# A change to a kernel

A Trainium2 kernel in Tile. Each change is traced through the code before it is run; then its result is given, and at the end why.

## The inputs

From the reference program:

~~~python
D_MODEL = 1024
BATCH = 1
SEQ = 512
DEPTH = 1
GRID_W = 64
CTX_LEN = 256
N_MIX_GROUPS = 4
D_GROUP = D_MODEL // N_MIX_GROUPS
D_MIX = N_MIX_GROUPS * D_GROUP
A_HEADS = 4
A_QK = 32
A_V = D_GROUP // A_HEADS
Q_BLOCK = 128
ROPE_BASE = 10000.0
B_HEADS = 4
B_DIM = D_GROUP // B_HEADS
WIN_R = 8
WIN_C = 16
POOL_SIZES = (2, 4, 8, 16)
POOL_CH = D_GROUP // len(POOL_SIZES)
HY_CH = D_GROUP
HY_ORDER = 2
HY_SHORT = 3
HY_BANDS = 16
HY_EMB = 1 + 2 * HY_BANDS
HY_HIDDEN = 64
HY_SIN_FREQ = 1.0
HY_MIN_DECAY = math.log(1e-2) / 1.5
HY_MAX_DECAY = math.log(1e-2) / 0.3
D_IN = 2 * A_HEADS * 2 * A_QK + A_HEADS * A_V + 3 * B_HEADS * B_DIM + D_GROUP + (HY_ORDER + 1) * HY_CH
N_EXPERTS = 16
N_EXPERT_GROUPS = 4
TOPK_GROUPS = 1
TOP_K = 2
D_EXPERT = 512
EPS = 1e-6
kernel_name = 'hybrid_diffusion_parallel_heads_moe'
F32 = jnp.float32
_drawn_inputs = setup_inputs
def setup_inputs(seed: int = 0) -> dict:
    key = jax.random.key(seed)
    ks = iter(jax.random.split(key, 40))
    def nrm(shape, s):
        return s * jax.random.normal(next(ks), shape, F32)
    return {
        'x': nrm((BATCH, SEQ, D_MODEL), 1.0),
        'c': nrm((BATCH, D_MODEL), 1.0),
        'ctx': nrm((BATCH, CTX_LEN, D_MODEL), 1.0),
        'c_ctx': nrm((D_MODEL,), 1.0),
        'norm1_g': 1.0 + nrm((DEPTH, D_MODEL), 0.1),
        'norm2_g': 1.0 + nrm((DEPTH, D_MODEL), 0.1),
        'ada_w': nrm((DEPTH, D_MODEL, 6 * D_MODEL), 0.5 * D_MODEL ** -0.5),
        'ada_b': nrm((DEPTH, 6 * D_MODEL), 0.02),
        'w_in': nrm((DEPTH, D_MODEL, D_IN), D_MODEL ** -0.5),
        'w_out': nrm((DEPTH, D_MIX, D_MODEL), D_MIX ** -0.5),
        'a_lambda': nrm((DEPTH, 4, A_QK), 0.1),
        'a_subln_g': 1.0 + nrm((DEPTH, A_V), 0.1),
        'b_rpb': nrm((DEPTH, B_HEADS, 2 * WIN_R - 1, 2 * WIN_C - 1), 0.1),
        'pool_w': nrm((DEPTH, len(POOL_SIZES), POOL_CH, POOL_CH), POOL_CH ** -0.5),
        'pool_scale': 1.0 + nrm((DEPTH, D_GROUP), 0.1),
        'hy_short_w': nrm((DEPTH, HY_SHORT, (HY_ORDER + 1) * HY_CH), 0.5),
        'hy_short_b': nrm((DEPTH, (HY_ORDER + 1) * HY_CH), 0.02),
        'hy_f_w1': nrm((DEPTH, HY_EMB, HY_HIDDEN), HY_EMB ** -0.5),
        'hy_f_b1': nrm((DEPTH, HY_HIDDEN), 0.1),
        'hy_f_w2': nrm((DEPTH, HY_HIDDEN, HY_HIDDEN), HY_HIDDEN ** -0.5),
        'hy_f_b2': nrm((DEPTH, HY_HIDDEN), 0.1),
        'hy_f_w3': nrm((DEPTH, HY_HIDDEN, HY_ORDER * 2 * HY_CH), HY_HIDDEN ** -0.5),
        'hy_f_b3': nrm((DEPTH, HY_ORDER * 2 * HY_CH), 0.1),
        'hy_skip': nrm((DEPTH, HY_ORDER, HY_CH), 0.5),
        'router_w': nrm((D_MODEL, N_EXPERTS), D_MODEL ** -0.5),
        'router_b': nrm((N_EXPERTS,), 0.01),
        'moe_w1': nrm((DEPTH, N_EXPERTS, D_MODEL, D_EXPERT), D_MODEL ** -0.5),
        'moe_w3': nrm((DEPTH, N_EXPERTS, D_MODEL, D_EXPERT), D_MODEL ** -0.5),
        'moe_w2': nrm((DEPTH, N_EXPERTS, D_EXPERT, D_MODEL), D_EXPERT ** -0.5),
        'final_g': 1.0 + nrm((D_MODEL,), 0.1),
    }
def setup_inputs(seed=0):
    import zlib
    import numpy as np
    out = dict(_drawn_inputs(seed))
    spreads = {}
    factors = {'a_lambda': 8.0, 'b_rpb': 32.416, 'a_subln_g': 3.203, 'pool_scale': 3.227}
    for name, (base, spread) in spreads.items():
        noise = np.random.default_rng([zlib.crc32(name.encode()), seed]).standard_normal(out[name].shape)
        drawn = base * np.exp(spread * noise) if base else spread * noise
        out[name] = jnp.asarray(drawn.astype(out[name].dtype))
    for name, factor in factors.items():
        out[name] = (out[name] * factor).astype(out[name].dtype)
    return out
~~~

## The kernel

This version passes the check below. Parts that the changes do not touch are left out, as marked.

~~~python
import math
from contextlib import ExitStack
import concourse.bass as bass
import concourse.tile as tile
from concourse import mybir
from concourse._compat import with_exitstack
F32 = mybir.dt.float32
F32R = mybir.dt.float32r
I32 = mybir.dt.int32
AF = mybir.ActivationFunctionType
ALU = mybir.AluOpType
AX = mybir.AxisListType
PSUM = bass.MemoryType.PSUM
# ... lines 14 to 41 left out
def tile_hybrid_block(ctx, tc, ins, out):
    nc = tc.nc
    V, A, G, T, SY = nc.vector, nc.scalar, nc.gpsimd, nc.tensor, nc.sync
    def open_pool(name, side=None, space=None):
        st = ExitStack()
        kw = {"space": space} if space is not None else {"reuse_waits": "tile"}
        if side is not None:
            kw["side"] = side
        return st.enter_context(tc.tile_pool(name=name, bufs=1, **kw)), st
    def classes(pool, *sizes):
        def get(shape, dt, name, bufs=None):
            n = 4 * math.prod(shape[1:])
            for size, cnt in sizes:
                if n <= size:
                    return pool.tile(shape, dt, tag=f"c{size}", name=name, bufs=cnt)
            raise ValueError(name)
        return get
    def f(ap):
        return ap.bitcast(F32)
    def split(hi, lo, src, eng=None):
        A.copy(hi, src)
        (eng or V).tensor_sub(lo, src, f(hi))
    def mm3(ps, a, b, start, stop):
        T.matmul(ps, a[0], b[0], start=start, stop=False)
        T.matmul(ps, a[0], b[1], start=False, stop=False)
        T.matmul(ps, a[1], b[0], start=False, stop=stop)
# ... lines 68 to 71 left out
    wsp, _s = open_pool("wsp", "left")
    ctx.enter_context(_s)
    dr = ctx.enter_context(tc.tile_pool(name="dr", bufs=1, space=DRAM))
    NRAW, NWH = 2, 2
    class Weights:
# ... lines 77 to 86 left out
        def split(self, upto):
            for i in range(len(self.hi), min(upto, len(self.srcs))):
                self.load(i + 1)
                if not self.srcs[i][1]:
                    self.hi[i] = None
                    continue
                hi = wsp.tile([128, 2048], F32R, tag="wh", name="wh", bufs=NWH)
                lo = wsp.tile([128, 2048], F32R, tag="wl", name="wl", bufs=NWH)
                if len(self.srcs[i]) > 2:
                    self.srcs[i][2](self.raw[i])
                split(hi, lo, self.raw[i], self.srcs[i][1])
                self.hi[i] = [hi, lo]
# ... lines 99 to 101 left out
        def get(self, i):
            self.load(i + 1 + self.ahead)
            self.split(i + 1)
            if self.hi[i] is None:
                return self.raw[i]
            return self.hi[i]
    def behind(ins, first, sync=True):
        kind = mybir.DependencyClass.Sync if sync else mybir.DependencyClass.NoSync
        tc.add_manual_dep(ins.ins, first.ins.name, mybir.DependencyInfo(kind, mybir.DependencyReason.DATA),
                          reason="load order")
# ... lines 112 to 180 left out
        A.activation(dst, ssq, AF.Sqrt, scale=1.0 / n, bias=epsb)
        V.reciprocal(dst, dst)
    def load_x(src, nt, first=None):
        xs = []
        for j in range(nt):
# ... lines 186 to 189 left out
            xs.append(t)
        return xs
    def norm_x(xs):
        nt = len(xs)
        rs = t1.tile([128, nt], F32, name=f"rs{nt}")
        for j in range(nt):
            s1 = t1.tile([128, 1024], F32, tag="xsq", name="xsq", bufs=1)
# ... lines 197 to 216 left out
    def sine(dst, p, bias):
        u = fw([64, 512], F32, "su")
        k = fw([64, 512], F32, "sk")
        V.tensor_scalar(u, p, bias, None, op0=ALU.add)
        V.tensor_scalar(k, u, TWO_PI_INV, MAGIC, op0=ALU.mult, op1=ALU.add)
        V.tensor_scalar(k, k, MAGIC, None, op0=ALU.subtract)
# ... lines 223 to 226 left out
        A.activation(dst, u, AF.Sin)
    def filters():
        p = xbank("f1", (64, 512))
        T.matmul(p, w1s, zt, start=True, stop=True)
# ... lines 231 to 235 left out
        T.matmul(p, w2s[:, 0:64], h1, start=True, stop=True)
# ... lines 237 to 240 left out
        for n in range(2):
            hh = fw([128, 4, 2, 256], F32, "hh")
            sqs = fw([128, 2, 256], F32, "sqs")
            for j in range(4):
                p = xbank("f3")
                T.matmul(p, h2[:, j * 128:(j + 1) * 128], w3s[:, n * 512:(n + 1) * 512], start=True, stop=True)
# ... lines 247 to 252 left out
                if n == 0 and j in (1, 2):
                    for q in range(2):
                        behind(G.dma_start(dftf[j - 1][q], ins["dftf"][:, j - 1, q]), W1.ld[LD_D])
# ... lines 256 to 258 left out
            for nm, op in (("s", ALU.add), ("d", ALU.subtract)):
                t = fw([128, 4, 256], F32, "hsd")
                (G if nm == "s" else V).tensor_tensor(t, hh[:, :, 0, :], hh[:, :, 1, :], op=op)
                split(hsp[nm][0], hsp[nm][1], t)
            yield 1
            ss = xbank("ss", (128, 256))
            for dd in range(2):
                T.matmul(ss, ones, sqs[:, dd, :], start=(dd == 0), stop=(dd == 1))
# ... lines 267 to 270 left out
            for ft in range(2):
                fwd = dftf[ft]
                pk = []
                for m in range(4):
                    p = xbank("fk", (128, 256))
# ... lines 276 to 279 left out
                    if m % 2 == 0:
                        t2 = fw([128, 2, 256], F32, "fk")
                        pk.append(t2)
# ... lines 283 to 295 left out
    split(s4[:, :, 0:2], s4[:, :, 2:4], sl)
    pm = pst.tile([128, 16, 4], F32, tag="t", name="pm", bufs=4)
# ... lines 298 to 300 left out
    def ada1():
        for c in range(8):
            t = W1.next()
            w = [hslot(c % 3 * 2 + q, [128, 2048], f"ad{q}") for q in range(2)]
            A.copy(w[0], t)
            for eng, cs_ in ((V, slice(0, ADC[c])), (G, slice(ADC[c], 2048))):
                if cs_.start < cs_.stop:
                    eng.tensor_sub(w[1][:, cs_], t[:, cs_], f(w[0][:, cs_]))
            wv = [t_.rearrange("p (k n) -> p k n", k=8) for t_ in w]
            p = jbank("ad", (4, 256))
            for k in range(8):
                for q in range(2):
                    T.matmul(p, s4[:, k, :], wv[q][:, k, :], start=(k == 0 and q == 0), stop=(k == 7 and q == 1))
            r = t1.tile([4, 256], F32, tag="adr", name="adr", bufs=1)
            A.copy(r, p)
            for m in range(2):
                T.transpose(pm[:, c * 2 + m, :], r[:, m * 128:(m + 1) * 128], ident[0:4, 0:4])
# ... lines 318 to 322 left out
    def modulate(xs, vi):
        nt = len(xs)
        n = nt * 128
        for k in range(8):
            p = tbank("xt")
            for j in range(nt):
                T.transpose(p[:, j * 128:(j + 1) * 128], xs[j][:, k * 128:(k + 1) * 128], ident)
            hf = t1.tile([128, 512], F32, tag="hf", name="hf", bufs=2)
            if vi == 0:
                hi, lo = hT[0][k // 4][:, k % 4, :], hT[1][k // 4][:, k % 4, :]
            else:
                hi, lo = hC[0][:, k, :], hC[1][:, k, :]
            A.activation(hi, p[:, :n], AF.Identity, scale=m1[:, k, vi:vi + 1], bias=md[:, k, vi:vi + 1])
            V.tensor_scalar(hf[:, :n], p[:, :n], m1[:, k, vi:vi + 1], md[:, k, vi:vi + 1], op0=ALU.mult, op1=ALU.add)
            (G if k % 2 else V).tensor_sub(lo, hf[:, :n], f(hi))
# ... lines 338 to 346 left out
    W1.split(9)
# ... lines 348 to 351 left out
    def ada_acc(get, i):
        acc = get([128, 1024], F32, "acc") if get else htp.tile([128, 1024], F32, tag="acc", name="acc", bufs=1)
# ... lines 354 to 361 left out
    def ada_fin(i, acc):
        for q in range(2):
            p = jbank("mr", (1, 512))
            T.matmul(p, ones[:, 0:1], acc[:, q * 512:(q + 1) * 512], start=True, stop=True)
            V.tensor_copy(acc[0:1, q * 512:(q + 1) * 512], p)
        A.dma_start(rowd[i:i + 1, :], acc[0:1, :])
        if i in (1, 2):
            p = jbank("rcol", (128, 8))
            for k in range(8):
                T.transpose(p[:, k:k + 1], acc[0:1, k * 128:(k + 1) * 128], ident[0:1, 0:1])
# ... lines 372 to 376 left out
    srcs, at = [(ins["w_in"][GS[0]], G)], {GS[0]: 0}
    for g, nx in zip(GS, GS[1:] + (None,)):
        if nx is not None:
            at[nx] = len(srcs)
            srcs.append((ins["w_in"][nx], G))
        ada_at[g] = [ada_seq.pop(0) for _ in range(ADA_N.get(g, 0))]
        for i, c in ada_at[g]:
            at[i, c] = len(srcs)
            srcs.append((ins["ada2"][i, c], None))
    rest = [(i, c) for i, c in ada_seq]
    for i, c in rest:
        at[i, c] = len(srcs)
        srcs.append((ins["ada2"][i, c], None))
# ... lines 390 to 404 left out
    def mid(g, get):
        k = GS.index(g) + 1
        flush()
        if k < len(GS):
            W2.split(at[GS[k]] + 1)
        for i, c in ada_at[g]:
# ... lines 411 to 414 left out
            if c == 3:
                fins.append((i, acc_of[i]))
# ... lines 417 to 419 left out
    def proj_T(g, with_ctx, use, get=None):
        w = proj_w(g)
        for m in range(2):
            pl = jbank("pl")
            for k in range(8):
                mm3(pl, [t[:, k, m * 128:(m + 1) * 128] for t in w], [hT[q][k // 4][:, k % 4, :] for q in range(2)],
# ... lines 426 to 436 left out
            if m == 0:
                if g == 9:
                    W2.split(1)
                else:
                    mid(g, get)
            use(m, pl, pc)
# ... lines 443 to 456 left out
    def put_mix(get, kt_, src):
        if kt_ // 2 in mixt:
            m = mixt[kt_ // 2]
            split(m[:, 0, kt_ % 2], m[:, 1, kt_ % 2], src)
            return
        put.append(kt_)
        t = get([128, 2, 512], F32R, "mx")
        split(t[:, 0], t[:, 1], src)
# ... lines 465 to 473 left out
    def short_conv(u, g, m, pl):
        hb = pw([128, 512], F32, "hb")
        A.copy(hb.rearrange("p (r c) -> p c r", r=8), pl.rearrange("p (c r) -> p c r", r=8))
        ct = g * 2 + m
        A.activation(u, hb, AF.Identity, scale=shw[:, 6 + ct:7 + ct], bias=shb[:, ct:ct + 1])
# ... lines 479 to 481 left out
    def tr_time(u):
        p = sbank("ut")
        uu = u.rearrange("p (s q) -> p s q", q=2)
        for j in range(4):
            T.transpose(p[:, j * 128:(j + 1) * 128], uu[:, (j % 2) * 128:(j % 2) * 128 + 128, j // 2], ident)
        return p.rearrange("p (j c) -> p j c", j=4)
    def use_v(m, pl, pc):
        u = pw([128, 512], F32, "hu")
        short_conv(u, 2, m, pl)
        p = tr_time(u)
        split(vt[:, 0, :, m * 128:(m + 1) * 128], vt[:, 1, :, m * 128:(m + 1) * 128], p)
    def use_x1(m, pl, pc):
        u = pw([128, 512], F32, "hu")
        short_conv(u, 0, m, pl)
        p = tr_time(u)
        A.copy(x1T[:, :, m * 128:(m + 1) * 128], p)
    def use_x2(m, pl, pc):
        short_conv(x2c[:, m, :], 1, m, pl)
# ... lines 500 to 504 left out
    def spectra(n, src, ys, n0, n1):
        for ft in range(2):
# ... lines 507 to 511 left out
            for par, pp in ((0, pe), (1, po)):
                for cs in range(2):
                    for st in range(2):
                        mm3(pp[:, cs * 256:(cs + 1) * 256],
                            [w[:, st, cs * 2 + par, :] for w in fwd],
                            [src[:, q, par * 2 + st, :] for q in range(2)], st == 0, st == 1)
            es = hw([128, 512], F32, "es")
            A.copy(es, pe)
# ... lines 520 to 543 left out
            split(y[:, 0], y[:, 1], t)
            ys.append(y)
            if ft == 1:
                yield n1 - n1 // 2
    def hyconv():
        ys = []
        yield from spectra(0, vt, ys, 4, 8)
        zt2 = hw([128, 2, 4, 256], F32R, "zt2")
        for par in range(2):
            p = xbank("pz")
            gi = dfti[par]
            for st in range(2):
                for ft in range(2):
                    for cs in range(2):
                        mm3(p[:, st * 256:(st + 1) * 256],
                            [gi[q][:, ft, cs, st * 128:(st + 1) * 128] for q in range(2)],
                            [ys[ft][:, q, par * 2 + cs, :] for q in range(2)],
                            ft == 0 and cs == 0, ft == 1 and cs == 1)
            z = hw([128, 2, 256], F32, "zz")
            V.tensor_mul(z, p.rearrange("p (s c) -> p s c", s=2), x1T[:, par * 2:par * 2 + 2, :])
            split(zt2[:, 0, par * 2:par * 2 + 2, :], zt2[:, 1, par * 2:par * 2 + 2, :], z)
            yield 1 if par == 0 else 4
        ys = []
        yield from spectra(1, zt2, ys, 4, 8)
        for m in range(2):
            p = xbank("py")
            for par in range(2):
                for ft in range(2):
                    for cs in range(2):
                        mm3(p[:, par * 256:(par + 1) * 256],
                            [ys[ft][:, q, par * 2 + cs, m * 128:(m + 1) * 128] for q in range(2)],
                            [dfti[par][q][:, ft, cs, :] for q in range(2)],
                            ft == 0 and cs == 0, ft == 1 and cs == 1)
# ... lines 577 to 592 left out
    def use_aqk(dst, rope, scale=1.0):
        def use(m, pl, pc):
            q = pw([128, 512], F32, "aq")
            A.activation(q, pl, AF.Copy, scale=scale)
            p = sbank("rp")
            T.matmul(p, rotp, q, start=True, stop=True)
# ... lines 599 to 603 left out
            split(qs[:, 0, :512], qs[:, 1, :512], q)
            n = 512
            if pc is not None:
                split(qs[:, 0, 512:], qs[:, 1, 512:], pc)
                n = 768
            for i in range(2):
                SY.dma_start(dst[i, m * 128:(m + 1) * 128, :], f(qs[:, i, :n]))
        return use
    def put_v(dst, get):
        def use(j, p):
            t = get([128, 256], F32, "bvs")
            (A.copy if j % 2 else V.tensor_copy)(t, p)
            SY.dma_start(dst[j * 128:(j + 1) * 128, :], t)
# ... lines 617 to 633 left out
    gb["g1"] = rb_.tile([128, 1024], F32, tag="gb", name="g1b", bufs=1)
# ... lines 635 to 640 left out
    def attnA():
        avs = aw([128, 6, 256], F32, "av")
        SY.dma_start(avs, avd.rearrange("(j p) c -> p j c", p=128))
        tiles = [(h, qt) for h in range(4) for qt in range(4)]
        qk, ss, st = {}, {}, {}
        def load(h):
            qs = aw([96, 2, 512], F32R, "qst")
            ks = aw([96, 2, 768], F32R, "kst")
            for cmp in range(2):
                r0 = h * 64 + cmp * 32
                for i, (qi, ki) in enumerate(((0, 0), (1, 0), (0, 1))):
# ... lines 652 to 654 left out
        def scores(h, qt, cmp):
            qs, ks = qk[h]
            s = pss.tile([128, 1024], F32, tag="s", name="s", bufs=2)
            q = qs[:, cmp, qt * 128:(qt + 1) * 128]
            T.matmul(s[:, 0:512], q, ks[:, cmp, 0:512], start=True, stop=True)
            T.matmul(s[:, 512:768], q, ks[:, cmp, 512:768], start=True, stop=True)
            ss[h, qt, cmp] = s
        def av(h, qp, aT):
            po = xbank("poA", (128, 256))
            for c in range(6):
                T.matmul(po, avs[:, c, (h // 2) * 128:(h // 2 + 1) * 128], aT[:, c, :], start=(c == 0), stop=(c == 5))
            rr = slice((h % 2) * 64, (h % 2) * 64 + 64)
            A.copy(st["os"][rr, qp * 256:(qp + 1) * 256], po[rr, :])
        def soft(ti, h, qt):
            if qt == 0 and h + 1 < 4:
                load(h + 1)
            ml = cst.tile([128, 4], F32, tag="ml", name="ml", bufs=6)
# ... lines 672 to 688 left out
        def outp(h, qt):
# ... lines 690 to 696 left out
            for g in range(2):
                n = 4 if g == 0 else 2
                p = xbank("tA", (128, n * 128))
                for i in range(n):
                    c = g * 4 + i
                    T.transpose(p[:, i * 128:(i + 1) * 128], a[:, c * 128:(c + 1) * 128], ident)
                (A.copy if g == 0 else V.tensor_copy)(aT[:, g * 4:g * 4 + n, qq * 128:qq * 128 + 128],
# ... lines 704 to 709 left out
            if qt == 3 and h % 2 == 1:
# ... lines 711 to 715 left out
                T.matmul(p, bone, o2, start=True, stop=True)
# ... lines 717 to 726 left out
        for ti, (h, qt) in enumerate(tiles):
# ... lines 728 to 733 left out
    def spill_b(m, shape, name, dst):
        if m == 0:
            near[name] = rb_.tile(shape, F32R, tag="rb", name=name + "0", bufs=NRB)
            return near[name], lambda: None
        t = pw(shape, F32R, name)
        return t, lambda: A.dma_start(dst, f(t[:]))
    def use_bk(m, pl, pc):
        t, put = spill_b(m, [128, 2, 768], "bk", bkd)
        split(t[:, 0, :512], t[:, 1, :512], pl)
        split(t[:, 0, 512:], t[:, 1, 512:], pc)
        put()
    def use_bq(m, pl, pc):
        q = pw([128, 512], F32, "bq")
        A.activation(q, pl, AF.Copy, scale=-0.125)
        t, put = spill_b(m, [128, 2, 512], "bq", bqd)
        split(t[:, 0], t[:, 1], q)
# ... lines 750 to 755 left out
    def use_pool(m, pl, pc):
# ... lines 757 to 760 left out
        A.copy(ub[:, PAD:PAD + 512].rearrange("p (r c) -> p c r", r=8), pl.rearrange("p (c r) -> p c r", r=8))
# ... lines 762 to 776 left out
        def fin():
            p = jbank("pp")
            T.matmul(p, pwt[:, m, :], sm, start=True, stop=True)
# ... lines 780 to 783 left out
        late.append(fin)
# ... lines 785 to 788 left out
    def projB():
        yield from proj_T(4, True, use_bk, pw)
        yield from proj_T(6, False, use_pool, pw)
        for i, _ in enumerate(proj_N(5, put_v(bvd, pw), pw)):
# ... lines 793 to 801 left out
    def attnB():
# ... lines 803 to 807 left out
        for g in range(2):
            mixt[g] = rel["r2"].tile([128, 2, 2, 512], F32R, tag="r2", name=f"mix{g}", bufs=NR2)
# ... lines 810 to 813 left out
        def bw(shape, dt, name, n):
            return bp_.tile(shape, dt, tag=name, name=name, bufs=n)
# ... lines 816 to 820 left out
        tiles = [(h, qt) for h in range(4) for qt in range(4)]
        ld, sB, st = {}, {}, {}
        def load(hp):
# ... lines 824 to 830 left out
            cs_ = slice(hp * 128, hp * 128 + 128)
            SY.dma_start(bv, bvd[:, cs_].rearrange("(j p) c -> p j c", p=128))
            SY.dma_start(bvx, bvd[64:448, cs_].rearrange("(j p) c -> p j c", p=128))
# ... lines 834 to 838 left out
        def scores(h, qt):
            bq, bk, _, _ = ld[h // 2]
            rr = slice((h % 2) * 64, (h % 2) * 64 + 64)
# ... lines 842 to 851 left out
        for ti, (h, qt) in enumerate(tiles):
# ... lines 853 to 862 left out
            ml = cst.tile([128, 4], F32, tag="ml", name="ml", bufs=6)
            V.tensor_sub(e[:, :256], p[:, :256], bias[:, qt, :])
            A.copy(e[:, 256:], p[:, 256:])
# ... lines 866 to 873 left out
            if rest and ti >= R0 and ti % RK == 0:
# ... lines 875 to 878 left out
                if not rest:
                    fins.append((i, acc_of[i]))
# ... lines 881 to 885 left out
            for i in range(4):
                T.transpose(p[:, i * 128:(i + 1) * 128], e[:, i * 128:(i + 1) * 128], ident)
            (A.copy if ti % 2 else V.tensor_copy)(eT[:, :, qq * 128:qq * 128 + 128],
                                                  p.rearrange("p (c q) -> p c q", q=128))
            if qq == 1:
# ... lines 891 to 893 left out
                for i in range(2):
                    T.matmul(po, bv[:, 4 + i, :], eT[:, 2 + i, :], start=(i == 0), stop=False)
                for q2 in range(2):
                    qt_ = qp * 2 + q2
                    for i in range(2):
                        vv_ = bv[:, (0 if qt_ == 0 else 2) + i, :] if qt_ in (0, 3) else bvx[:, qt_ - 1 + i, :]
                        T.matmul(po[:, q2 * 128:(q2 + 1) * 128], vv_, eT[:, i, q2 * 128:(q2 + 1) * 128], start=False,
                                 stop=(q2 == 1 and i == 1))
                rr = slice((h % 2) * 64, (h % 2) * 64 + 64)
                A.copy(st["os"][rr, qp * 256:(qp + 1) * 256], po[rr, :])
# ... lines 904 to 928 left out
    def wo_unit(w, half, j, kh, ks):
        p = psb.tile([128, 512], F32, tag="w", name="pw", bufs=4)
# ... lines 931 to 937 left out
    def wout1():
# ... lines 939 to 952 left out
        for half in range(2):
            w2.append(W2.next())
# ... lines 955 to 960 left out
    for i, _ in enumerate(fillB):
# ... lines 962 to 983 left out
    T.matmul(p, ones, rsum, start=True, stop=True)
    A.copy(b16, p)
# ... lines 986 to 988 left out
    V.scalar_tensor_tensor(sc2b, sc2b, 1.0, n2b, op0=ALU.add, op1=ALU.mult)
    plT = {}
    def rlogit(j, half):
        p = psb.tile([128, 512], F32, tag="w", name="tH", bufs=4)
        for i in range(4):
            k = half * 4 + i
            T.transpose(p[:, i * 128:(i + 1) * 128], xl[j][:, k * 128:(k + 1) * 128], ident)
        ht = we([128, 4, 128], F32, "htr")
        A.copy(ht, p.rearrange("p (c q) -> p c q", q=128))
        if half == 0:
            plT[j] = jbank("plT", (16, 128))
        for i in range(4):
            k = half * 4 + i
            T.matmul(plT[j], rw2[:, k, :], ht[:, i, :], start=(k == 0), stop=(k == 7))
    put_h = {}
    def rnorm(j):
# ... lines 1005 to 1007 left out
        A.activation(s1, xv, AF.Square, accum_out=r)
        rstd_of(r, r, 1024.0)
        lt = we([16, 128], F32, "lt")
        A.copy(lt, plT[j])
        p = xbank("pl2", (128, 16))
        T.transpose(p, lt, ident[0:16, 0:16])
# ... lines 1014 to 1016 left out
        for n in range(2):
            cs_ = slice(n * 512, n * 512 + 512)
            V.scalar_tensor_tensor(hl[:, cs_], xv[:, cs_], r, sc2b[:, cs_], op0=ALU.mult, op1=ALU.mult)
            G.tensor_add(hl[:, cs_], hl[:, cs_], sh2b[:, cs_])
# ... lines 1021 to 1024 left out
    for n, (j, half) in enumerate(units):
# ... lines 1026 to 1038 left out
    MB = {"ohp": ("x", 4), "xTs": ("x", 4), "xT0": ("x", 4), "xT1": ("x", 4), "ysb": ("y", 2), "yhi": ("x", 4), "ylo": ("x", 4), "hsum": ("hsum", 1),
          "hs": ("hs", 2), "hxs": ("hx", 2), "hx0": ("hx", 2), "hx1": ("hx", 2)}
    def mp(shape, dt, name):
        tag, n = MB[name]
        return mo_.tile(shape, dt, tag=tag, name=name, bufs=n)
    def small(shape, name, dt=F32):
# ... lines 1045 to 1049 left out
    V.tensor_reduce(mx, lg, axis=AX.X, op=ALU.max)
    sco = small([128, 4, 16], "r_sc")
    V.tensor_tensor(sco, lg, mx.to_broadcast([128, 4, 16]), op=ALU.subtract)
    last_act = A.activation(sco, sco, AF.Exp)
    behind(put_h[3](), last_act, False)
    wp_s.close()
    V.tensor_reduce(mx, sco, axis=AX.X, op=ALU.add)
    V.reciprocal(mx, mx)
    V.tensor_tensor(sco, sco, mx.to_broadcast([128, 4, 16]), op=ALU.mult)
    sel = small([128, 4, 16], "r_sel")
    V.tensor_tensor(sel, sco, b4(rbias), op=ALU.add)
# ... lines 1061 to 1066 left out
    V.tensor_reduce(fl(gs), pr, axis=AX.X, op=ALU.max)
    def ranks(dst, src, n, nm):
# ... lines 1069 to 1074 left out
        V.tensor_reduce(dst, t.rearrange("p n m a b -> p (n m) (a b)"), axis=AX.X, op=ALU.add)
# ... lines 1076 to 1088 left out
    T.matmul(pc_, ones, fl(M), start=True, stop=True)
    pp_ = xbank("ppos", (128, 64))
    T.matmul(pp_, ltri, fl(M), start=True, stop=True)
# ... lines 1092 to 1095 left out
    V.scalar_tensor_tensor(key, cnt, 16.0, ekey, op0=ALU.mult, op1=ALU.add)
# ... lines 1097 to 1100 left out
    V.tensor_reduce(rk, cmp_, axis=AX.X, op=ALU.add)
# ... lines 1102 to 1129 left out
        V.tensor_scalar(q_, sk, MAGIC, None, op0=ALU.add)
        V.tensor_scalar(q_, q_, MAGIC, None, op0=ALU.subtract)
# ... lines 1132 to 1141 left out
    def lookup(p, ohp, oht, msk, val, k4, after=None, vafter=None):
# ... lines 1143 to 1145 left out
        if vafter is not None:
            behind(o, vafter, False)
        for i in range(k4.start, k4.stop):
            m = T.matmul(fl(p), ohp[:, i, :], oht[:, i].rearrange("p a b -> p (a b)"), start=(i == 0), stop=(i == 7))
            if after is not None:
                behind(m, after, False)
# ... lines 1152 to 1155 left out
    ohp = mp([128, 8, 128], F32R, "ohp")
# ... lines 1157 to 1159 left out
    halves = (slice(0, 4), slice(4, 8))
# ... lines 1161 to 1164 left out
    V.tensor_scalar(ids, pid, OOB, None, op0=ALU.add)
    NXG = 2
    order = [0, 1, 8, 9, 2, 10, 3, 11, 4, 12, 5, 13, 6, 7, 14, 15]
    tiles = []
    for s in order:
        for q in range(2 if ND_LO <= s < ND_LO + ND else 1):
            col = s + q + (s > ND_LO) + (s > ND_LO + 1)
            tiles.append((s, q, s >= NE - NSM or (s == ND_LO + 1 and q == 1), col))
# ... lines 1173 to 1178 left out
        return G.indirect_dma_start(out=xg[0:rows], out_offset=None, in_=hld[:, :],
                                    in_offset=bass.IndirectOffsetOnAxis(ap=tab["ids"][0:rows, 0, tix:tix + 1], axis=0),
                                    bounds_check=511, oob_is_err=False)
    for i in range(NXG):
        gin = gather(xgs[i], tiles[i][3], rows_of(i))
    gate = small([128, 2, 4], "r_gate")
    tt = small([128, 2, 4, 16], "r_tt")
    behind(V.tensor_tensor(tt, oh, sco[:, None].to_broadcast([128, 2, 4, 16]), op=ALU.mult), crit, False)
    V.tensor_reduce(gate, tt, axis=AX.X, op=ALU.add)
# ... lines 1188 to 1201 left out
    A.copy(gsl, pgt[:, 0, :])
    gsl_op = V.tensor_add(gsl, gsl, pgt[:, 1, :])
    tab["gsl"] = gsl
    behind(V.tensor_tensor(cmp_, rk[:, None, :].to_broadcast([128, 16, 16]),
# ... lines 1206 to 1208 left out
    V.tensor_reduce(eos, cmp_, axis=AX.X, op=ALU.add)
    eosi = small([128, 16], "r_eosi", I32)
    behind(G.tensor_copy(eosi, eos), gin, False)
    cap = small([128, 16], "r_cap")
    behind(V.tensor_scalar(cap, un, -64.0, None, op0=ALU.mult), crit, False)
# ... lines 1214 to 1216 left out
    V.tensor_scalar(nx, cd, 0.5, None, op0=ALU.is_gt)
    for th in (128.5, 256.5):
        V.scalar_tensor_tensor(nx, cd, th, nx, op0=ALU.is_gt, op1=ALU.add)
# ... lines 1220 to 1222 left out
    V.tensor_tensor_scan(xi, nx, zz, 0.0, op0=ALU.add, op1=ALU.add)
# ... lines 1224 to 1226 left out
    psm, psm_s = open_pool("psm", None, PSUM)
# ... lines 1228 to 1231 left out
    def ring_tile(name):
        pool, tag, n = ring[rot[0] % len(ring)]
        rot[0] += 1
        return pool.tile([128, 2048], F32, tag=tag, name=name, bufs=n)
    mw = ins["moe_w"]
    mwr = mw.rearrange("e c p n -> (e c p) n")
    g2b = rb_.tile([128, 1024], F32, tag="gb", name="g2b", bufs=1)
    SY.dma_start(g2b, rowd[3].partition_broadcast(128))
    def x_prep(xg, get, small=False):
# ... lines 1241 to 1244 left out
        r = 64 if small else 128
        for g in range(2):
            p = psm.tile([128, 4, r], F32, tag="tp", name="tpx", bufs=2)
            for i in range(4):
                k = g * 4 + i
                T.transpose(p[:, i, :], xg[0:r, k * 128:(k + 1) * 128], ident[0:r, 0:r])
            k4 = slice(g * 4, g * 4 + 4)
            if small:
                split(xT[:, k4, 0, :], xT[:, k4, 1, :], p)
            else:
                split(xT[0][:, k4, :], xT[1][:, k4, :], p)
# ... lines 1256 to 1261 stand in the diff
            return T.matmul(ps, x[:, k, :], w[1], start=False, stop=stop)
        else:
            mm3(ps, [t[:, k, :] for t in x], w, start, stop)
    def up(st, c, w):
        if c == 0:
            tag, n = st.get("pt", ("h", 2))
            st["ph"] = psm.tile([128, 2, 512], F32, tag=tag, name="h", bufs=n)
        wv = [t_.rearrange("p (k n) -> p k n", k=4) for t_ in w]
        for i in range(4):
            k = (c // 2) * 4 + i
            mm(st, st["ph"][:, c % 2, :], st["xT"], k, [v[:, i, :] for v in wv], k == 0, k == 7)
    def act(st, tix, get):
        ph = st["ph"]
        r = 128
        if st["small"]:
            r = 64
            sb = get([64, 2, 512], F32, "hsum")
            A.copy(sb, ph[64:128])
# ... lines 1280 to 1282 left out
        A.activation(hs, ph[:, 0], AF.Silu)
        V.scalar_tensor_tensor(hs, hs, tab["gsl"][0:r, tix:tix + 1], ph[:, 1], op0=ALU.mult, op1=ALU.mult)
        st["hs"] = hs
    def act_t(st, get):
        r = 64 if st["small"] else 128
        p = psm.tile([128, 4, r], F32, tag="tp", name="tph", bufs=2)
        for i in range(4):
            T.transpose(p[:, i, :], st["hs"][:, i * 128:(i + 1) * 128], ident[0:r, 0:r])
        if st["small"]:
            hx = get([128, 4, 2, 64], F32R, "hxs")
            split(hx[:, :, 0, :], hx[:, :, 1, :], p)
            st["hx"] = hx.rearrange("p k a b -> p k (a b)")
        else:
# ... lines 1296 to 1320 stand in the diff
            if st["small"]:
                A.copy(ysb[:, cs_], pf[64:128, cs_])
                V.tensor_add(ysb[:, cs_], pf[0:64, cs_], ysb[:, cs_])
                V.tensor_mul(ysb[:, cs_], ysb[:, cs_], g2b[0:64, cs_])
            else:
                V.tensor_mul(ysb[:, cs_], pf[:, cs_], g2b[:, cs_])
        G.indirect_dma_start(out=xld[:, :],
                             out_offset=bass.IndirectOffsetOnAxis(ap=tab["ids"][0:r, 0, tix:tix + 1], axis=0),
                             in_=ysb, in_offset=None, bounds_check=511, oob_is_err=False, compute_op=ALU.add)
    NW = 4
    AHEAD = 3
    LAST, WL = 2, 10
    NPO = 1
    WC = 1280
    def w_moe(i):
        i %= NW
        pool, x, n = (wsp, "", NWH) if i < NWH else (rc_, "2", NW - NWH)
        return [pool.tile([128, 2048], F32R, tag=q + x, name=q, bufs=n) for q in ("wh", "wl")]
    of = lambda s: [t for t, x in enumerate(tiles) if x[0] == s]
# ... lines 1340 to 1342 left out
    for n, s in enumerate(order):
# ... lines 1344 to 1347 left out
    chunks = []
    last_use = {}
    for i, (t, c) in enumerate(steps):
        k = (tiles[t][0], c)
        if k not in chunks:
            chunks.append(k)
        last_use[k] = i
    eids = {}
    wq = {}
    flight = []
    def paced(ins):
        if len(flight) >= 3:
            tc.add_manual_dep(ins.ins, flight[-3].ins.name,
# ... lines 1361 to 1367 stand in the diff
        return [slice(i * 512 // n, (i + 1) * 512 // n) for i in range(n)]
    k4v = lambda t: t.rearrange("p (k n) -> p k n", k=4)
    def load_w(t, s, c):
        if s < 2:
            src = mw[s, c]
        else:
            if s not in eids:
                eids[s] = SY.value_load(eosi[0:1, s:s + 1], min_val=0, max_val=NE - 1)
            src = mw[bass.ds(eids[s], 1), c].rearrange("e p n -> p (e n)")
        if (s, c) not in byc:
            paced(SY.dma_start(t, src))
            return
        src = mw[bass.ds(eids[s], 1), 4:6].rearrange("e c p (k n) -> p (e c) k n", k=2)
        for cs_ in cuts((s, c)):
            o = (c - 4) * 512
            for i in range(2):
                ld = SY.dma_start(k4v(t)[:, 2 * i:2 * i + 2, cs_], src[:, i, :, o + cs_.start:o + cs_.stop])
            flight.append(ld)
    loads = [k for k in chunks if k[0] < 2] + [k for k in chunks if k[0] > 1]
    raws = {}
    last_sub = []
    def load_next():
        kl = loads[len(raws)]
        raws[kl] = ring_tile("mw")
        load_w(raws[kl], *kl)
    def ensure(m):
        n = len(wq)
        while n <= m:
            k = chunks[n]
            while k not in raws:
                load_next()
# ... lines 1399 to 1425 stand in the diff
    prepped = [0]
    def prep_next():
        k = prepped[0]
        if k < len(tiles):
            sts[k]["xT"] = x_prep(xgs[k % NXG], mp, tiles[k][2])
            if k + NXG < len(tiles):
                gather(xgs[k % NXG], tiles[k + NXG][3], rows_of(k + NXG))
            prepped[0] += 1
    NDN = 2
    dup = mo_.tile([128, 2, 64], F32, name="dup")
    V.tensor_copy(dup, ident[:, None, 0:64].to_broadcast([128, 2, 64]))
    idf = small([128, NDN], "d_id")
    dense, ohd = [], []
    def dense_ids():
        for i in range(NDN):
            st, tix = sts[len(tiles) - NDN + i], tiles[len(tiles) - NDN + i][3]
            if st["small"]:
                t_ = small([128, 1], "d_t")
                V.tensor_copy(t_, ids[:, 0, tix:tix + 1])
                p = psm.tile([128, 1], F32, tag="tp", name="dup", bufs=2)
                T.matmul(p, fl2(dup), t_, start=True, stop=True)
                V.tensor_copy(idf[:, i:i + 1], p)
            else:
                V.tensor_copy(idf[:, i:i + 1], ids[:, 0, tix:tix + 1])
            ohd.append(mo_.tile([128, 512], F32R, name=f"ohd{i}"))
# ... lines 1451 to 1465 stand in the diff
    for i, (t, c) in enumerate(steps):
        k = (tiles[t][0], c)
        m = cidx[k]
        ensure(m)
        for d in range(1, 2):
            if m + d < len(chunks) and (m + d < NW or last_use[chunks[m + d - NW]] < i):
                ensure(m + d)
        st = sts[t]
        while prepped[0] < len(tiles) and first[prepped[0]] <= i + AHEAD:
            prep_next()
        if c < 4:
            up(st, c, wq[k])
        else:
            if c == 4:
                act_t(st, mp)
            down(st, c, wq[k], k)
        if c == 3:
            act(st, tiles[t][3], mp)
        if k in byc:
            dense_y(st, mp, c - 4, cuts(k))
        elif c == 5:
            if t < len(tiles) - NDN:
                finish(st, tiles[t][3], mp)
            else:
# ... lines 1490 to 1496 stand in the diff
    fg = half(big[4], 0)
    r0 = [cst.tile([128, 2], F32, name=f"xr{j}") for j in range(4)]
    dst = sts[len(tiles) - NDN:]
# ... lines 1500 to 1518 stand in the diff
            if j == 0:
                behind(o, flight[-1], False)
        for n in range(2):
            for i in range(NDN):
                for j in range(4):
                    delta(j, i, n)
            if n == 1:
                A.activation(exw, f(dst[-1]["yd"][1][:, 1023:1024]), AF.Sqrt, scale=0.0, bias=epsb)
            for j in range(4):
                xv, o, r = xvs[j], os_[j], r0[j][:, 0:1]
                V.tensor_add(xv[:, H[n]], pds[j, n], xv[:, H[n]])
                A.activation(o[:, H[1]], xv[:, H[n]], AF.Square, accum_out=r0[j][:, n:n + 1])
                if n == 0:
                    G.tensor_mul(o[:, H[0]], xv[:, H[0]], fg[:, H[0]])
# ... lines 1533 to 1535 left out
                A.activation(o[:, H[0]], o[:, H[0]], AF.Copy, scale=r)
                V.scalar_tensor_tensor(o[:, H[1]], xv[:, H[1]], r, fg[:, H[1]], op0=ALU.mult, op1=ALU.mult)
                for h in H:
# ... lines 1539 to 1541 left out
    with tc.If(nxv > 0):
        ov_, ov_s = open_pool("over", "left")
        owp = {"owh": (wsp, "wh", NWH), "owl": (wsp, "wl", NWH)}
        def ow(shape, dt, name):
            pool, tag, n = owp.get(name, (ov_, name, 1))
            return pool.tile(shape, dt, tag=tag, name=name, bufs=n)
# ... lines 1548 to 1567 left out
        for nm, val in (("i", vid), ("g", vg)):
            o_ = ow([128, 8, val.shape[2], NX], F32R, "ox" + nm)
            p = psm.tile([128, val.shape[2], NX], F32, tag="tp", name="px" + nm, bufs=2)
# ... lines 1571 to 1574 left out
            px.append(p)
# ... lines 1576 to 1578 left out
        A.copy(tab["gsl"], px[1][:, 0, :])
# ... lines 1580 to 1582 left out
        for i in range(NX):
            st = {"small": False, "pt": ("y", 1)}
            gather(xo, i)
            st["xT"] = x_prep(xo, ow)
            for c in range(6):
                t = big[2]
                G.indirect_dma_start(out=t, out_offset=None, in_=mwr,
                                     in_offset=bass.IndirectOffsetOnAxis(ap=wix[:, i, c:c + 1], axis=0))
                w = [ow([128, 2048], F32R, q) for q in ("owh", "owl")]
                split(w[0], w[1], t)
                if c == 4:
                    act(st, i, ow)
                    act_t(st, ow)
                (up if c < 4 else down)(st, c, w)
            finish(st, i, ow)
        ov_s.close()
        last()
    mo_s.close()
    rs_s.close()
    rb_s.close()
    rx_s.close()
    r2_s.close()
    psm_s.close()
def _consts():
    import numpy as np
    f32 = np.float32
    c = {}
    pos = np.arange(S)
    t_of = (pos % 8) * 64 + pos // 8
    ca = np.zeros((128, NC_A), f32)
# ... lines 1613 to 1636 left out
    cs = np.stack([np.cos(ang), np.sin(ang)], 0).astype(f32)
    c["rope"] = np.ascontiguousarray(cs[:, :, i % 16].transpose(2, 0, 1))
# ... lines 1639 to 1644 left out
    c["zt"] = np.ascontiguousarray(z[par].T)
    lo, hi = math.log(1e-2) / 1.5, math.log(1e-2) / 0.3
    deltas = np.abs(np.linspace(lo, hi, 256, dtype=f32))
# ... lines 1648 to 1653 left out
    mats = [np.cos(we), np.cos(wo), np.sin(we), np.sin(wo), np.cos(we).T, np.sin(we).T]
# ... lines 1655 to 1664 left out
    for w in (2, 4, 8, 16):
        cnt.append(np.clip(ti + w // 2, 0, S) - np.clip(ti - w // 2, 0, S))
# ... lines 1667 to 1669 left out
def _layout(inp):
# ... lines 1671 to 1679 left out
    colf = lambda a: a.reshape(-1, 128).T
# ... lines 1681 to 1748 left out
~~~

## The check

Each version is built for the chip and then run in the instruction-level simulator with its race detector on. The run must end, and the outputs must be finite and agree with the reference within bounds. A version can fail by a data race, a semaphore race, a deadlock, NaN or inf, wrong values, a read of memory that it has not written, or a refusal by the build. The simulator fills memory that was never written with NaN and refuses most reads of bytes that still belong to an earlier tile. Tile gives a tile its slot at its first write; tiles of one tag take their slots in the order in which the code first writes them, while other ready work may be reordered; a deadlock over slots is found when the kernel is built.

## Change 1, to the kernel above

~~~diff
--- before.py
+++ after.py
@@ -1256,6 +1256,7 @@
         if small:
             return xT.rearrange("p k a b -> p k (a b)")
         return xT
+    fl2 = lambda t: t.rearrange("p a b -> p (a b)")
     def mm(st, ps, x, k, w, start, stop):
         if st["small"]:
             T.matmul(ps, x[:, k, :], w[0], start=start, stop=False)
@@ -1296,25 +1297,31 @@
             st["hx"] = [get([128, 4, 128], F32R, f"hx{q}") for q in range(2)]
             split(st["hx"][0], st["hx"][1], p)
     def down(st, c, w, k_=None):
-        if c == 4:
-            st["py"] = psm.tile([128, 2, 512], F32, tag="y", name="y", bufs=1)
+        if k_ in byc:
+            if c == 4:
+                pds["a"] = psm.tile([128, 2, 512], F32, tag="y", name="y", bufs=1)
+                pds["b"] = psm.tile([128, 2, 512], F32, tag="h", name="y", bufs=2)
+                st["py"] = [pds["a"][:, 0], pds["b"][:, 0]]
+        elif c == 4:
+            p = psm.tile([128, 2, 512], F32, tag="y", name="y", bufs=1)
+            st["py"] = [p[:, 0], p[:, 1]]
+            st["pf"] = fl2(p)
         if k_ in byc:
             wv = [k4v(t_) for t_ in w]
             for cs_ in cuts(k_):
                 for i in range(4):
-                    o = mm(st, st["py"][:, c - 4, cs_], st["hx"], i, [v[:, i, cs_] for v in wv], i == 0, i == 3)
+                    o = mm(st, st["py"][c - 4][:, cs_], st["hx"], i, [v[:, i, cs_] for v in wv], i == 0, i == 3)
             pe_last[:] = [o]
             return
         wv = [t_.rearrange("p (k n) -> p k n", k=2) for t_ in w]
         for i in range(2):
             fk = (c - 4) * 2 + i
             for n in range(2):
-                mm(st, st["py"][:, n, :], st["hx"], fk, [v[:, i, n * 512:(n + 1) * 512] for v in wv], fk == 0, fk == 3)
+                mm(st, st["py"][n], st["hx"], fk, [v[:, i, n * 512:(n + 1) * 512] for v in wv], fk == 0, fk == 3)
     def finish(st, tix, get, parts=1):
         r = 64 if st["small"] else 128
         ysb = get([r, 1024], F32, "ysb")
-        py = st["py"]
-        pf = py.rearrange("p a b -> p (a b)")
+        pf = st["pf"]
         w = 1024 // parts
         for n in range(parts):
             cs_ = slice(n * w, n * w + w)
@@ -1361,7 +1368,10 @@
                               mybir.DependencyInfo(mybir.DependencyClass.Sync, mybir.DependencyReason.DATA),
                               reason="loads in flight")
         flight.append(ins)
+    NFINE = 4
+    H = [slice(0, 512), slice(512, 1024)]
     byc = chunks[-2:]
+    pds = {}
     pe_last = []
     def cuts(k):
         n = LAST if k == chunks[-1] else 1
@@ -1399,27 +1409,28 @@
             t, w = raws[k], w_moe(n)
             cs = cuts(k)
             for ps in cs:
-                if len(cs) == 1:
-                    v = [t] + w
-                    wc = (0, 0, 2048, 0)[n] if n < NW else WC
-                    end = 2048
+                pl = []
+                if len(cs) > 1:
+                    e = ps.stop - ps.start
+                    pl.append(([k4v(x)[:, :, ps] for x in [t] + w], e, WL * e // 16))
+                elif k in chunks[len(chunks) - NFINE:]:
+                    pl += [([x[:, h] for x in [t] + w], 1024, WC // 2) for h in (slice(0, 1024), slice(1024, 2048))]
                 else:
-                    v = [k4v(x)[:, :, ps] for x in [t] + w]
-                    end = ps.stop - ps.start
-                    wc = WL * end // 16
-                ci = A.copy(v[1], v[0])
-                if n < 4:
-                    behind(ci, last_act, False)
-                for eng, e in ((V, slice(0, wc)), (G, slice(wc, end))):
-                    if e.start < e.stop:
-                        q = [x[..., e] for x in v]
-                        o = eng.tensor_sub(q[2], q[0], f(q[1]))
-                        if n == 3:
-                            behind(o, gin, False)
-                        if eng is V:
-                            last_sub[:] = [o]
-                        if n < NW and eng is V:
-                            behind(o, gsl_op, False)
+                    pl.append(([t] + w, 2048, (0, 0, 2048, 0)[n] if n < NW else WC))
+                for v, end, wc in pl:
+                    ci = A.copy(v[1], v[0])
+                    if n < 4:
+                        behind(ci, last_act, False)
+                    for eng, e in ((V, slice(0, wc)), (G, slice(wc, end))):
+                        if e.start < e.stop:
+                            q = [x[..., e] for x in v]
+                            o = eng.tensor_sub(q[2], q[0], f(q[1]))
+                            if n == 3:
+                                behind(o, gin, False)
+                            if eng is V:
+                                last_sub[:] = [o]
+                            if n < NW and eng is V:
+                                behind(o, gsl_op, False)
             wq[k] = w
             n += 1
     sts = [{"small": t[2]} for t in tiles]
@@ -1451,15 +1462,21 @@
             for j in range(4):
                 V.tensor_scalar(ohd[i][:, j * 128:(j + 1) * 128], iota, float(128 * j), idf[:, i:i + 1], op0=ALU.add,
                                 op1=ALU.is_equal)
-    fl2 = lambda t: t.rearrange("p a b -> p (a b)")
     def dense_y(st, get, n, cs):
         if n == 0:
-            st["yd"] = [get([128, 1024], *x) for x in ((F32, "ysb"), (F32R, "yhi"), (F32R, "ylo"))]
+            st["yd"] = [get([128, 1024], *x) for x in ((F32, "ysb"), (F32R, "yhi"), (F32R, "ylo"))[:3 - (ONE and st["small"])]]
         for c in cs:
             cs_ = slice(n * 512 + c.start, n * 512 + c.stop)
-            y, hi, lo = [t[:, cs_] for t in st["yd"]]
-            V.tensor_mul(y, st["py"][:, n, c], g2b[:, cs_])
-            split(hi, lo, y)
+            y, hi = [t[:, cs_] for t in st["yd"][:2]]
+            V.tensor_mul(y, st["py"][n][:, c], g2b[:, cs_])
+            if len(st["yd"]) == 3:
+                split(hi, st["yd"][2][:, cs_], y)
+            else:
+                A.copy(hi[0:64], y[0:64])
+                V.tensor_sub(ylo[64:128, cs_], y[0:64], f(hi[0:64]))
+                V.tensor_add(hi[64:128], ylo[64:128, cs_], y[64:128])
+    ONE = True
+    ylo = mp([128, 1024], F32, "ysb")
     dense_ids()
     nxv = nc.values_load(nxi[0:1, 0:1], min_val=0, max_val=NX)
     cidx = {k: i for i, k in enumerate(chunks)}
@@ -1490,7 +1507,6 @@
                 for n in range(2):
                     dense_y(st, mp, n, cuts(k))
     half = lambda t, i: t[:, (i % 2) * 1024:(i % 2) * 1024 + 1024]
-    H = [slice(0, 512), slice(512, 1024)]
     big = [ring_tile("fin") for _ in range(5)]
     xvs = [half(big[j // 2], j) for j in range(4)]
     os_ = [half(big[2 + j // 2], j) for j in range(4)]
@@ -1500,19 +1516,21 @@
     SY.dma_start(fg, ins["fg"].partition_broadcast(128))
     def delta(j, i, n):
         if i == 0:
-            if n == 1 and j < 2:
+            if (j, n) in ((3, 0), (0, 1)):
                 pds[j, n] = psm.tile([128, 512], F32, tag="tp", name="pd", bufs=2)
+            elif (j, n) in ((2, 0), (1, 1)):
+                pds[j, n] = pds["ab"[n]][:, 1]
             else:
                 if j % 2 == 0:
                     pds["p"] = psm.tile([128, 2, 512], F32, tag="h", name="pd", bufs=2)
                 pds[j, n] = pds["p"][:, j % 2]
-        for q in range(2):
-            o = T.matmul(pds[j, n], ohd[i][:, j * 128:(j + 1) * 128], dst[i]["yd"][1 + q][:, H[n]],
-                     start=(i == 0 and q == 0), stop=(i == NDN - 1 and q == 1))
+        ys = dst[i]["yd"][1:]
+        for q, y in enumerate(ys):
+            o = T.matmul(pds[j, n], ohd[i][:, j * 128:(j + 1) * 128], y[:, H[n]],
+                         start=(i == 0 and q == 0), stop=(i == NDN - 1 and q == len(ys) - 1))
             if q == 0 and (i, n) in HOLD:
                 behind(o, pe_last[0], False)
     HOLD = ((0, 1),)
-    pds = {}
     def last():
         for j in range(4):
             o = SY.dma_start(xvs[j], xld[j * 128:(j + 1) * 128, :])
~~~

### Trace

1. The hunks, in the diff's order.
- `fl2` moves up, before `mm`.
- `down` now hands out `st["py"]` as a list of two banks. For the last two chunks it takes `pds["a"]` (PSUM tag "y", bufs=1) and `pds["b"]` (tag "h", bufs=2), each two banks, with `[:, 0]` of each as the output. Otherwise it takes one "y" tile and also sets `st["pf"]`.
- `finish` reads `st["pf"]`.
- `NFINE`, `H` and `pds` are defined earlier, next to `byc`.
- `ensure` cuts the split of the last four chunks into pieces.
- `dense_y` gets a small form with two operands, through `ylo` (SBUF tag "y", 2 bufs in `MB`).
- `delta` places (2,0) in `pds["a"][:, 1]`, (1,1) in `pds["b"][:, 1]`, and (3,0) and (0,1) in tag "tp".

2. Names. `pds`, `byc` and `H` are set before the steps loop calls `down`, and `fl2` is set before `down` and `dense_ids`. `ONE` and `ylo` are set before the loop that calls `dense_y`. `down` in the overflow path passes `k_=None`, which is not in `byc`, so it takes the `elif c == 4` arm and sets `pf`. In the main loop `finish` runs only for `t < len(tiles) - NDN`, whose chunks are not those of the last slot in `order`, so `pf` exists. Every name resolves.

3. `ensure`. A fine chunk gives two pieces of 1024 columns: V does 0:640 and G 640:1024 in each. The pieces cover 0:1024 and 1024:2048, so both halves of `w[0]` and `w[1]` are written before `wq[k]` is read. The cut chunk keeps its old `k4v` views, with `WL * e // 16` as before. In the loop `for eng, e`, the name `e` is rebound only after its integer value has gone into `pl`. Nothing is left unwritten.

4. Is the small `dense_y` right in value? For a small tile the stationary operand holds 64 hi columns and 64 lo columns, so rows 0-63 and 64-127 of the product must be summed; the old `finish` does so with `pf[64:128]` and `pf[0:64]`. Here `y` is written on all 128 rows. `A.copy(hi[0:64], y[0:64])` rounds; the residue goes to `ylo[64:128]`; `V.tensor_add(hi[64:128], ylo[64:128, cs_], y[64:128])` adds it to the lower rows. `ohd` comes from ids copied to both halves by `dup`, so the matmul sums both rows. The lower rows are small corrections, and rounding them costs little. The values hold.

5. Legality of those operands. `tensor_sub` has both SBUF inputs at partition 0 and its output at 64; `tensor_add` has both inputs at 64. The Trainium skill's VectorE page warns of two SBUF inputs that start in different quadrants, and neither instruction has that. `tensor_mul` reads one PSUM operand and one SBUF operand. All are permitted.

6. SBUF tag "y" with two slots. `ylo` is first written in the first small `dense_y`, after that tile's `y`. If both dense tiles are small, the order is y0, `ylo`, y1, and y1 waits for y0, whose last reader is the `tensor_add` of its own tile. `ylo` keeps one slot and y1 gets the other. The overflow's `ysb` comes from `ov_`. No cycle arises here.

7. PSUM tag "h", two slots. `pds["b"]` takes one while the last tile's `ph` is released after `act`. In `last`, n=0 opens `pds["p"]` for j=0,1; n=1 opens another for j=2,3, which needs the first one's slot, freed by the n=0 `V.tensor_add` reads. `pds["b"]` lives until (1,1) is read. Two slots suffice in the main path. Matmuls go to the second bank of each tile while `dense_y` reads the first, so banks stay apart.

8. PSUM tag "y", one slot. The bank count: "tp" 2 tiles of one bank, "h" 2 of two, "y" 1 of two, 8 banks in all, so "y" cannot have a spare. Who accesses `pds["a"]` last? In `last()`, `pds[j, n] = pds["ab"[n]][:, 1]` for (2,0): matmuls write it and `V.tensor_add(xv[:, H[n]], pds[j, n], xv[:, H[n]])` reads it.

9. What lies in the code between the first write of `pds["a"]` and that use? The block `with tc.If(nxv > 0):` ends with `ov_s.close()` and `last()`. Before that call, for each i in `range(NX)`, it sets `st = {"small": False, "pt": ("y", 1)}`. At c=0 `up` runs `tag, n = st.get("pt", ("h", 2))` and takes `psm.tile([128, 2, 512], F32, tag=tag, name="h", bufs=n)`, which is tag "y" with one slot. At c=4 `down` takes another "y" tile. So new "y" tiles are first written after `pds["a"]` and before its last accesses.

10. Can `pds["a"]` give up its slot earlier? A tile's release depends on all its accessors, among them the matmuls and the `tensor_add` of this later `last()`. The overflow `ph` then waits for them. Can they be moved ahead? The `tensor_add` reads `xv`, loaded by `SY.dma_start(xvs[j], xld[...])`, and `xld` is written by the accumulating scatter in the overflow's `finish`. That scatter needs `ysb`, which needs the overflow's `pf` in tag "y". The chain is: overflow "y" tile → release of `pds["a"]` → `tensor_add` in `last` → load of `xld` → overflow `finish` → overflow "y" tile. It closes.

11. Does it matter whether the branch is taken at run time? No; the block is traced and scheduled in any case, so slots are assigned for it. Lines 1539 to 1541, between the end of `last` and this `If`, are left out, and a call for the other branch may stand there; an earlier call of `last` would only add accessors of `pds["a"]` and not remove those of the printed call.

12. Why did the earlier version not meet this? There `last` used only tags "tp" and "h", and the "y" tile of the last dense slot ended with `dense_y`, so the overflow could take "y". The new reuse of bank `a[:, 1]` removes that. `pds["b"]` is also held across the overflow, but the overflow's `up` and `down` take no "h" tile, so one spare slot remains and that tag does not close a cycle.

13. Weighing. The arithmetic, partitions, banks and the "h" and SBUF "y" tags hold. The single-slot PSUM "y" tag closes a cycle on every schedule, independent of the data. The forecast is that the build finds a deadlock over slots at the overflow block's first "y" tile.

Verdict before the run: it deadlocks (chance of passing: 7 in 100).

### Result

The version deadlocked.

~~~text
DeadlockException: Deadlock detected!
Tile pd_8137 (needed by I-8138, InstMatmult from kernel.py::1529) is waiting for a slot of tag 'h' of pool 'psm' (bufs=2); all of that tag's slots are held by pd_8112, y_6679.
Tile h_6917 (needed by I-6918, InstMatmult from kernel.py::65) is waiting for a slot of tag 'y' of pool 'psm' (bufs=1); all of that tag's slots are held by y_6678.
Tile owh_6952 (needed by I-6954, InstTensorCopy from kernel.py::62) is waiting for a slot of tag 'wh' of pool 'wsp' (bufs=2); all of that tag's slots are held by owh_6913, owh_6933.
If the tiles on a line above must be live at the same time, raise bufs= for their tag or give some of them another tag.
  line 1762, in kernel: with _tile.TileContext(nc, schedule_with_timeline_sim=True) as tc:
~~~

## Trying a fix

Steps 8 to 10 found the fault: y_6678 is `pds["a"]`, h_6917 is the overflow's first `ph`. Contrary to step 12, `pds["b"]` (y_6679) also blocks: pd_8137 needs its slot or pd_8112's. The overflow's `last()` needs fresh tiles for both.

~~~diff
--- before.py
+++ after.py
@@ -1615,4 +1615,6 @@
             finish(st, i, ow)
         ov_s.close()
+        pds["a"] = psm.tile([128, 2, 512], F32, tag="y", name="y", bufs=1)
+        pds["b"] = psm.tile([128, 2, 512], F32, tag="h", name="y", bufs=2)
         last()
     mo_s.close()
~~~

The old pair now has no accessor in the overflow block, so its first "y" tile can take the slot. The fresh `pds["a"]` is first written after all overflow "y" tiles. In "h" the order is the n=0 pair, `pds["b"]`, then the n=1 pair, which waits only for the n=0 adds. Only second banks are written and read. A left-out earlier call of `last` likely keeps the old pair. A hidden second fault is the remaining risk. Chance of passing: 87 in 100.

The patched version passed the check.

The run confirms that a fresh pair before the overflow's `last()` clears the deadlock; the patched version was not run on a chip. It cures the fault for the check. The printed call of `last()` no longer reuses the old pair's second banks; that reuse stays only in a call that would stand in the left-out lines. "Contrary to step 12" is not shown: the overflow's `up` and `down` take no "h" tile, and the "h" wait can follow from "y". The fresh `pds["b"]` was not tested alone. That an earlier `last` keeps the old pair is a guess at left-out lines.

## Why change 1 failed

A slot of a tag with one buffer goes to the next tile only after every accessor of the tile that holds it, here also those traced after the overflow work. This follows from how Tile releases tiles: the release depends on all accessors.

Before the change, `delta` took its banks from "tp" and "h" alone, so nothing in `last()` touched a "y" tile.

On a chip. The build stops while the instructions are being ordered, so no program exists and nothing reaches a chip.

The trace in hindsight. Steps 8 to 10 decided it and hold: the single "y" slot, then the chain through `last()` and `xld`.

Step 12 holds that "h" closes no cycle of its own. The message does not contradict it: the tile that waits for "h" belongs to `last()`, and the slot of its n=0 pair comes free through adds that wait for the overflow's scatter. No run tested "h" alone.

The patched version passed with step 4's small-tile arithmetic and step 6's `ylo` in SBUF tag "y" unchanged, so the check found no fault in either. Step 11 rightly held that an earlier call in the left-out lines would not undo the chain.

To carry over. When a change reuses the spare bank of a PSUM tile in later code, list every tile of the same tag first written between the two uses, optional branches included, and ask whether the late use depends on that work.
